# A change to a kernel

A Trainium2 kernel in Tile. Each change is traced through the code before it is run; then its result is given, and at the end why.

## The inputs

From the reference program:

~~~python
D_MODEL = 1024
BATCH = 1
SEQ = 256
DEPTH = 2
HGRN_HEADS = 8
HGRN_EXPAND = 128
HGRN_VDIM = 128
HGRN_KEY_WIDTH = HGRN_HEADS * HGRN_EXPAND
HGRN_VAL_WIDTH = HGRN_HEADS * HGRN_VDIM
HGRN_SCALE = HGRN_EXPAND ** -0.5
CHUNK = 64
F_MIN = 1e-6
CONV_CH = D_MODEL
CONV_K = 3
D_FF = 2816
N_EXPERTS = 8
TOP_K = 2
EPS = 1e-6
N_DENSE = (DEPTH + 1) // 2
N_MOE = DEPTH // 2
IN_SPLITS = (HGRN_KEY_WIDTH, HGRN_KEY_WIDTH, HGRN_VAL_WIDTH, HGRN_VAL_WIDTH,
             CONV_CH, CONV_CH, CONV_CH, D_MODEL, D_MODEL)
IN_WIDTH = sum(IN_SPLITS)
DEPTH_2 = 4
N_MIXERS = 3
N_HYENA = (DEPTH_2 + 2) // 3
N_ATTN = (DEPTH_2 + 1) // 3
N_POOL = DEPTH_2 // 3
HY_ORDER = 2
HY_SHORT = 3
HY_EMB = 33
HY_BANDS = (HY_EMB - 1) // 2
HY_FW = 64
HY_INNER = 2
HY_TARGET = 1e-2
HY_FAST_PCT = 0.3
HY_SLOW_PCT = 1.5
HY_MIN_DECAY = math.log(HY_TARGET) / HY_SLOW_PCT
HY_MAX_DECAY = math.log(HY_TARGET) / HY_FAST_PCT
HEAD_DIM = 64
N_HEADS = D_MODEL // HEAD_DIM
N_KV = N_HEADS // 4
WINDOW = 128
def setup_inputs(seed=0):
    out = dict(first_inputs(seed))
    for name, value in second_inputs(seed + 1).items():
        if name != "x":
            out[name + "_2"] = value
    return out
def setup_inputs(seed=0):
    import zlib
    import numpy as np
    out = dict(_drawn_inputs(seed))
    spreads = {}
    factors = {'lower_bounds': 3.55,
     'norm_mix_2': 2.992,
     'hy_b_in_2': 4.079,
     'hy_conv_b_2': 3.91,
     'hy_f_b1_2': 3.917,
     'hy_f_freq_2': 8.0,
     'at_q_gain_2': 8.0,
     'at_k_gain_2': 8.0,
     'at_sink_2': 8.0,
     'pl_b_2': 3.997,
     'pl_scale_2': 38.231,
     'norm_ffn_2': 4.029,
     'hy_b_out_2': 4.496,
     'rel_table_2': 3.459}
    for name, (base, spread) in spreads.items():
        noise = np.random.default_rng([zlib.crc32(name.encode()), seed]).standard_normal(out[name].shape)
        drawn = base * np.exp(spread * noise) if base else spread * noise
        out[name] = jnp.asarray(drawn.astype(out[name].dtype))
    for name, factor in factors.items():
        out[name] = (out[name] * factor).astype(out[name].dtype)
    return out
~~~

## The kernel

This version passes the check below. Parts that the changes do not touch are left out, as marked.

~~~python
# ... lines 1 to 5 stand in the diff
from concourse import mybir
from concourse.masks import make_identity
from concourse._compat import with_exitstack
F32 = mybir.dt.float32
F32R = mybir.dt.float32r
I32 = mybir.dt.int32
AF = mybir.ActivationFunctionType
ALU = mybir.AluOpType
AX = mybir.AxisListType
P = 128
L = 256
NT = 2
D = 1024
KB = D // P
FF = 2816
FK = FF // P
NE = 8
EPS = 1e-6
F_MIN = 1e-6
HEADS = 8
CHUNK = 64
HGRN_SCALE = 128 ** -0.5
NH = 16
NKV = 4
HD = 64
HALF = 512
NF = 2 * L
FW = 64
EMB = 33
STRIPS = [(c, min(HALF, FF - c)) for c in range(0, FF, HALF)]
VEC_ROWS = [
    ("norm_mix", 16), ("norm_ffn", 16), ("final_norm", 8), ("conv_w", 48),
    ("lower_bounds", 16), ("hgrn_norm_w", 2), ("norm_mix_2", 32), ("norm_ffn_2", 32),
# ... lines 39 to 48 left out
def shape_constants():
# ... lines 50 to 75 left out
    oh = np.zeros((32, 512), f32)
    oh[bucket[ok], np.nonzero(ok)[0]] = 1.0
    c["relhot"] = oh
    c["relmask"] = np.broadcast_to(np.where(ok, 0.0, -1e30).astype(f32), (NH, 512)).copy()
    s = np.arange(P)[:, None]
    tt = np.arange(P)[None, :]
    ms = [(s // 8 == tt // 8) & (s <= tt)]
    for h in (8, 16, 32, 64):
        ms.append((s // (2 * h) == tt // (2 * h)) & (s % (2 * h) < h) & (tt % (2 * h) >= h))
    c["lmask"] = np.stack(ms, 1).astype(np.uint8)
    pm = np.zeros((L, 4, L), np.float64)
    for g, wdw in enumerate((2, 4, 8, 16)):
        r = wdw // 2
        for q in range(L):
            a0, a1 = max(q - r, 0), min(q + r + 1, L)
            pm[a0:a1, g, q] += 1.0 / (a1 - a0)
            pm[q, g, q] -= 1.0
    c["poolm"] = pm.astype(f32)
# ... lines 94 to 98 left out
class Net:
    def __init__(self, ctx, tc, A):
        self.tc, self.nc, self.A = tc, tc.nc, A
        nc = self.nc
        self.cp = ctx.enter_context(tc.tile_pool(name="cp", bufs=1))
        self.wp = ctx.enter_context(tc.tile_pool(name="wp", bufs=1))
        self.ap = ctx.enter_context(tc.tile_pool(name="ap", bufs=1))
        self.sp = ctx.enter_context(tc.tile_pool(name="sp", bufs=1))
# ... lines 107 to 112 stand in the diff
    def big(self, shape, dt=F32):
        return self.ap.tile(shape, dt, tag="A", name=self.nm("A"), bufs=NBIG)
    def key(self, shape, dt=F32):
# ... lines 116 to 135 stand in the diff
    def setup(self):
        nc, cp, A = self.nc, self.cp, self.A
        self.ident = cp.tile([P, P], F32, name="ident")
        make_identity(nc, self.ident)
        self.xs = []
        for h in range(2):
            t = cp.tile([P, NT, HALF], F32, name=f"x{h}")
            nc.sync.dma_start(t, A["x"][0].rearrange("(n p) d -> p n d", p=P)[:, :, h * HALF:(h + 1) * HALF])
            self.xs.append(t)
        raw = self.tmp([P, VEC_N // P, P])
        nc.sync.dma_start(raw, A["vecs"].rearrange("(n p) d -> p n d", p=P))
        self.vecs = cp.tile([P, VEC_N], F32, name="vecs")
        pt = self.tbank()
# ... lines 149 to 151 left out
        self.mhalf = cp.tile([P, 32], F32, name="mhalf")
        nc.gpsimd.memset(self.mhalf, -0.5)
        self.lmask = cp.tile([P, 5, P], mybir.dt.uint8, name="lmask")
        nc.sync.dma_start(self.lmask, A["c_lmask"])
        self.scanm = cp.tile([P, L], F32, name="scanm")
        nc.sync.dma_start(self.scanm, A["c_scanm"])
    def rsqrt(self, out, ss, n, scale):
        nc = self.nc
        v = self.small(n)
        nc.gpsimd.tensor_scalar(v, ss, float(scale), EPS, op0=ALU.mult, op1=ALU.add)
        nc.gpsimd.tensor_tensor(out, v, self.mhalf[:, :n], op=ALU.pow)
    def weights(self, w, kb0, nkb, c0, ncol):
        nc = self.nc
        raw = self.ring([P, 4, HALF])
# ... lines 166 to 168 left out
        for k in range(0, nkb, 2):
            n = min(2, nkb - k)
            hi = self.wp.tile([P, 2, HALF], F32R, tag="wh", name=self.nm("wh"), bufs=NHI)
# ... lines 172 to 177 left out
    def split(self, ps, hi, lo, scale=None):
# ... lines 179 to 185 left out
    def mm3(self, out, ah, al, wh, wl, first, last):
        mm = self.nc.tensor.matmul
        mm(out, ah, wh, start=first, stop=False)
        mm(out, ah, wl, start=False, stop=False)
        mm(out, al, wh, start=False, stop=last)
    def transposed(self, src, hi, lo, kb0, scales=None):
        nc = self.nc
        n = src.shape[2] // P
        for j in range(0, n, 2):
            w = min(2, n - j)
            pt = self.tbank()
            for i in range(w):
                for tt in range(NT):
                    nc.tensor.transpose(pt[:, i * L + tt * P:i * L + (tt + 1) * P],
                                        src[:, tt, (j + i) * P:(j + i + 1) * P], self.ident)
            if scales is None:
                self.split(pt[:, :w * L].rearrange("p (k t) -> p k t", t=L),
                           hi[:, kb0 + j:kb0 + j + w, :], lo[:, kb0 + j:kb0 + j + w, :])
            else:
                for i in range(w):
                    self.split(pt[:, i * L:(i + 1) * L], hi[:, kb0 + j + i, :], lo[:, kb0 + j + i, :],
                               scales(kb0 + j + i))
    def operand(self, n=KB):
        hi = self.big([P, n, L], F32R)
        lo = self.big([P, n, L], F32R)
        return hi, lo
# ... lines 212 to 217 left out
    def rms(self, xs):
        nc = self.nc
        ss = self.small(4)
# ... lines 221 to 229 left out
    def strip(self, act, w, c0, n=HALF, nk=KB, kb_base=0):
        hi, lo = act
        pts = [self.bank() for _ in range(NT)]
        for k0 in range(0, nk, 4):
            nkb = min(4, nk - k0)
            parts = self.weights(w, k0, nkb, c0, n)
            for g in range(0, nkb, 2):
                for tt in range(NT):
                    for k in range(g, min(g + 2, nkb)):
                        kb = k0 + k
                        a, b = self.sl(hi, kb, tt), self.sl(lo, kb, tt)
                        self.mm3(pts[tt][:, :n], a, b, *parts[k], kb == 0, kb == nk - 1)
        return pts
# ... lines 243 to 247 left out
    def ffn(self, gain, w1, w3, w2):
# ... lines 249 to 262 left out
        def down(g, i):
            for h in range(2):
                po = self.strip(g, w2[8 * P * i:], h * HALF, HALF, min(8, FK - 8 * i))
# ... lines 266 to 299 left out
    def hybrid(self, layer):
        nc = self.nc
        A = self.A
# ... lines 303 to 307 left out
        C = self.key([P, HEADS, L])
        K = self.key([P, HEADS, L])
        Q = self.key([P, HEADS, L])
        V = self.key([P, NT, D])
# ... lines 312 to 320 left out
        for s in range(2):
            ps = self.strip(act, w, D + s * HALF)
            z = self.tmp([P, NT, HALF])
            for tt in range(NT):
                nc.scalar.activation(z[:, tt, :], ps[tt], AF.Copy, scale=r[:, tt:tt + 1])
            for j in (0, 2):
                pt = tpair(z, j)
                h = 4 * s + j
                nc.scalar.activation(C[:, h:h + 2, :], v2(pt), AF.Sigmoid)
                nc.scalar.activation(K[:, h:h + 2, :], v2(pt), AF.Sigmoid, scale=-1.0)
            if layer > 0:
                for h in range(4 * s, 4 * s + 4):
                    nc.vector.tensor_scalar(C[:, h, :], C[:, h, :], self.lb1[:, h:h + 1], self.lb[:, h:h + 1],
                                            op0=ALU.mult, op1=ALU.add)
                    nc.vector.tensor_scalar(K[:, h, :], K[:, h, :], self.lb1[:, h:h + 1], None, op0=ALU.mult)
            hs = C[:, 4 * s:4 * s + 4, :]
            nc.vector.tensor_scalar(hs, hs, F_MIN, None, op0=ALU.max)
        for s in range(2):
            hs = C[:, 4 * s:4 * s + 4, :]
            nc.scalar.activation(hs, hs, AF.Ln)
            for h in range(4 * s, 4 * s + 4):
                nc.vector.tensor_tensor_scan(C[:, h, :], self.scanm, C[:, h, :], 0.0, op0=ALU.mult, op1=ALU.add)
        for s in range(2):
            ps = self.strip(act, w, s * HALF)
            q = self.tmp([P, NT, HALF])
            for tt in range(NT):
                nc.scalar.activation(q[:, tt, :], ps[tt], AF.Sigmoid, scale=r[:, tt:tt + 1])
                nc.vector.scalar_tensor_tensor(q[:, tt, :], ps[tt], rq[:, tt:tt + 1], q[:, tt, :],
                                               op0=ALU.mult, op1=ALU.mult)
            for j in (0, 2):
                pt = tpair(q, j)
                nc.scalar.activation(Q[:, 4 * s + j:4 * s + j + 2, :], v2(pt), AF.Copy)
        for s in range(2):
# ... lines 354 to 396 stand in the diff
            b = self.tmp([P, NT, HALF])
            for tt in range(NT):
                nc.scalar.activation(b[:, tt, :], ps[tt], AF.Copy, scale=r[:, tt:tt + 1])
            ps = self.strip(act, w, 6 * D + s * HALF)
# ... lines 401 to 404 left out
            for j in (0, 2):
                pt = v2(tpair(b, j))
                for i in range(2):
                    kb = 4 * s + j + i
                    cw = lambda tap: self.vec("conv_w", layer * 24 + tap * 8 + kb)
                    a = acc[:, j + i, :]
                    nc.scalar.activation(a, pt[:, i, :], AF.Copy, scale=cw(2))
# ... lines 412 to 415 left out
            ps = self.strip(act, w, 5 * D + s * HALF)
            c = self.tmp([P, NT, HALF])
            for tt in range(NT):
                nc.scalar.activation(c[:, tt, :], ps[tt], AF.Copy, scale=r[:, tt:tt + 1])
            for j in (0, 2):
                pt = v2(tpair(c, j))
# ... lines 422 to 427 stand in the diff
            for s in range(2):
                ps = self.strip(act, w, c0 + s * HALF)
                for tt in range(NT):
                    nc.scalar.activation(t[:, tt, s * HALF:(s + 1) * HALF], ps[tt], AF.Sigmoid,
                                         scale=r[:, tt:tt + 1])
        mh, ml = self.operand()
        for h in range(2):
            hs = slice(h * HALF, (h + 1) * HALF)
            pa = self.strip((oh, ol), A["w_proj_hgrn"][layer], h * HALF)
            pb = self.strip((cvh, cvl), A["w_proj_conv"][layer], h * HALF)
            m = self.tmp([P, NT, HALF])
            for tt in range(NT):
                nc.vector.tensor_tensor(m[:, tt, :], pa[tt], ga[:, tt, hs], op=ALU.mult)
                nc.vector.tensor_tensor(gb[:, tt, hs], pb[tt], gb[:, tt, hs], op=ALU.mult)
                nc.vector.tensor_tensor(m[:, tt, :], m[:, tt, :], gb[:, tt, hs], op=ALU.add)
            self.transposed(m, mh, ml, 4 * h)
        for h in range(2):
            po = self.strip((mh, ml), A["w_out"][layer], h * HALF)
# ... lines 446 to 453 stand in the diff
            for tt in range(NT):
                ps = self.tbank()
                for i in range(4):
# ... lines 457 to 468 stand in the diff
        nc.vector.tensor_tensor(zk, zk, k, op=ALU.mult)
        gram(zk, zq, 0)
        for lvl, h in ((1, 8), (2, 16), (3, 32), (4, 64)):
# ... lines 472 to 475 left out
            ref = view(c, 0)[:, :, h - 1:h].to_broadcast([P, nb, h])
            nc.vector.tensor_tensor(view(z, 0), ref, view(c, 0), op=ALU.subtract)
            if h < 64:
                nc.vector.tensor_tensor(view(z, 1), view(c, 1), ref, op=ALU.subtract)
                nc.scalar.activation(z, z, AF.Exp)
            else:
                z2 = self.tmp([P, 4, L])
                ch = lambda t, j: t[:, :, j * CHUNK:(j + 1) * CHUNK]
                tot = lambda j: c[:, :, (j + 1) * CHUNK - 1:(j + 1) * CHUNK].to_broadcast([P, 4, CHUNK])
                nc.vector.tensor_tensor(ch(z2, 0), ch(z, 0), tot(1), op=ALU.add)
                nc.vector.tensor_tensor(ch(z2, 1), tot(1), ch(c, 1), op=ALU.subtract)
# ... lines 487 to 494 left out
            gram(z, z, lvl)
        nc.vector.tensor_tensor(z2[:, :, :P], z2[:, :, :P], k[:, :, :P], op=ALU.mult)
        nc.vector.tensor_tensor(z2[:, :, P:], z2[:, :, P:], q[:, :, P:], op=ALU.mult)
# ... lines 498 to 504 stand in the diff
        nc.sync.dma_start(rw, A["router_w"][0].rearrange("(k p) e -> p k e", p=P))
        rh, rl = self.tmp([P, KB, NE], F32R), self.tmp([P, KB, NE], F32R)
        nc.scalar.activation(rh, rw, AF.Copy)
        nc.vector.tensor_tensor(rl, rw, rh.bitcast(F32), op=ALU.subtract)
        hi, lo = act
        lg = self.small(16).rearrange("p (n e) -> p n e", e=NE)
        iota = self.cp.tile([P, P], F32, name="iota")
        ioti = self.cp.tile([P, P], I32, name="ioti")
        nc.gpsimd.iota(ioti, [[1, P]], base=0, channel_multiplier=0)
        nc.gpsimd.tensor_copy(iota, ioti)
        mask = self.cp.tile([P, NT, NE], F32, name="mask")
        gate = self.cp.tile([P, NT, NE], F32, name="gate")
        ps = self.tbank()
        for tt in range(NT):
            for kb in range(KB):
# ... lines 520 to 524 left out
                nc.tensor.matmul(o, b, rl[:, kb, :], start=False, stop=kb == KB - 1)
        for tt in range(NT):
            l = lg[:, tt, :]
            nc.vector.tensor_scalar(l, ps[:, tt * NE:(tt + 1) * NE], r[:, tt:tt + 1], None, op0=ALU.mult)
            top = self.small(8)
            nc.vector.max(top, l)
            idx = self.small(8, mybir.dt.uint32)
            nc.vector.max_index(idx, top, l)
            idf = self.small(8)
            nc.vector.tensor_copy(idf, idx)
            o0, o1 = self.small(8), self.small(8)
# ... lines 536 to 538 left out
            e = self.small(3)
            nc.vector.tensor_tensor(e[:, 0:1], top[:, 1:2], top[:, 0:1], op=ALU.subtract)
# ... lines 541 to 559 left out
        for tt in range(NT):
# ... lines 561 to 564 left out
    def moe(self):
        nc, A = self.nc, self.A
        r = self.rms(self.xs)
        gain = lambda kb: self.vec("norm_ffn", 8 + kb)
# ... lines 569 to 578 left out
        ps = self.tbank()
        for tt in range(NT):
# ... lines 581 to 628 left out
    def expert(self, e, xh, xl, new, pt, r, gate):
        nc, A = self.nc, self.A
        w1, w3, w2 = A["expert_w1"][0][e], A["expert_w3"][0][e], A["expert_w2"][0][e]
        def strip(ps, ah, al, w, c0, n, nk, first=True, last=True):
            for k0 in range(0, nk, 4):
                nkb = min(4, nk - k0)
                parts = self.weights(w, k0, nkb, c0, n)
                for k in range(nkb):
                    kb = k0 + k
                    self.mm3(ps[:, :n], ah[:, kb, :], al[:, kb, :], *parts[k], first and kb == 0, last and kb == nk - 1)
        def up(strips):
            g2 = self.big([P, 2, 8, P], F32R)
            for c0, n in strips:
# ... lines 642 to 646 left out
                tp = self.tbank()
# ... lines 648 to 650 left out
                self.split(tp[:, :n].rearrange("p (k t) -> p k t", t=P), g2[:, 0, kb:kb + m, :], g2[:, 1, kb:kb + m, :])
            return g2
        po = []
        def down(g2, i):
            if not po:
                po.extend(self.bank() for _ in range(2))
            for h in range(2):
                strip(po[h], g2[:, 0], g2[:, 1], w2[8 * P * i:], h * HALF, HALF, min(8, FK - 8 * i), i == 0, i == 2)
# ... lines 659 to 664 left out
        for h in range(2):
            yh, yl = self.tmp([P, HALF], F32R), self.tmp([P, HALF], F32R)
            self.split(po[h], yh, yl, gate)
            for tt in range(NT):
                ps = self.tbank()
# ... lines 670 to 682 left out
    def broadcast(self, row):
        n = row.shape[0]
        t = self.tmp([P, n])
        self.nc.sync.dma_start(t, row.unsqueeze(0).to_broadcast([P, n]))
# ... lines 687 to 693 stand in the diff
        nc.sync.dma_start(self.idft, A["c_idft"].rearrange("(n p) f -> p n f", p=P))
    def sine(self, h, ps, b, fr):
        nc = self.nc
        a, n = self.tmp([FW, L]), self.tmp([FW, L])
        nc.vector.tensor_scalar(a, ps, b, fr, op0=ALU.add, op1=ALU.mult)
        magic = 1.5 * 2.0 ** 23
        nc.vector.tensor_scalar(n, a, 1.0 / (2.0 * math.pi), magic, op0=ALU.mult, op1=ALU.add)
        nc.vector.tensor_scalar(n, n, -magic, None, op0=ALU.add)
        c1 = 6.28125
        c2 = float(np.float32(0.0019340515136718750))
        c3 = 2.0 * math.pi - c1 - c2
        for c in (c1, c2, c3):
            nc.vector.scalar_tensor_tensor(a, n, -c, a, op0=ALU.mult, op1=ALU.add)
        pi = 3.1415925
        nc.vector.tensor_scalar(a, a, -pi, pi, op0=ALU.max, op1=ALU.min)
# ... lines 709 to 716 stand in the diff
        nc.sync.dma_start(w1, A["hy_f_w1_2"][s])
        wi = self.tmp([FW, 2, FW])
        nc.sync.dma_start(wi, A["hy_f_wi_2"][s].rearrange("j a b -> a j b"))
        row = self.tmp([4, FW])
        nc.sync.dma_start(row[0:1, :], A["hy_f_b1_2"][s:s + 1, :])
        nc.sync.dma_start(row[1:3, :], A["hy_f_bi_2"][s])
        nc.sync.dma_start(row[3:4, :], A["hy_f_freq_2"][s:s + 1, :])
        tp = self.tbank()
        nc.tensor.transpose(tp[:FW, :4], row, self.ident[:4, :4])
        cols = self.small(4)
        nc.vector.tensor_copy(cols[:FW], tp[:FW, :4])
        h = self.tmp([FW, L])
        ps = self.tbank()
        nc.tensor.matmul(ps[:FW, :L], w1, zt, start=True, stop=True)
        self.sine(h, ps[:FW, :L], cols[:FW, 0:1], cols[:FW, 3:4])
        for j in range(2):
            ps = self.tbank()
            nc.tensor.matmul(ps[:FW, :L], wi[:, j, :], h, start=True, stop=True)
            h = self.tmp([FW, L])
            self.sine(h, ps[:FW, :L], cols[:FW, 1 + j:2 + j], cols[:FW, 3:4])
        ones = self.small(1)
        nc.gpsimd.memset(ones, 1.0)
        K = [[self.key([P, NT, D]) for _ in range(2)] for _ in range(2)]
        inv = self.cp.tile([P, 16], F32, name=self.nm("inv"))
        for ch in range(2):
            cs = slice(ch * HALF, (ch + 1) * HALF)
            dec = self.ring([P, NT, HALF])
            nc.sync.dma_start(dec, A["c_decay"].rearrange("(n p) c -> p n c", p=P)[:, :, cs])
            for o in range(2):
                w3 = self.ring([FW, 2, HALF])
                nc.sync.dma_start(w3, A["hy_f_w3_2"][s].rearrange("k (d o c) -> k d o c", d=2, o=2)[:, :, o, cs])
                eo = []
                pn = self.tbank()
                for tt in range(NT):
                    f = self.tmp([P, 2, HALF])
                    for d in range(2):
                        ps = self.bank()
# ... lines 754 to 759 left out
                    nc.vector.tensor_tensor(t[:, 1, :], f[:, 0, :], f[:, 1, :], op=ALU.subtract)
                    eo.append(t)
# ... lines 762 to 766 left out
                sums = self.small(16)
                nc.vector.tensor_copy(sums, pn[:, :16])
                nc.vector.tensor_reduce(inv[:, o * 8 + ch * 4:o * 8 + ch * 4 + 4],
                                        sums.rearrange("p (t i d) -> p i t d", t=2, d=2), axis=AX.XY, op=ALU.add)
                for ri in range(2):
                    for fb in range(2):
                        ps = self.bank()
                        for tt in range(NT):
                            f0 = ri * L + fb * P
                            nc.tensor.matmul(ps, dft[:, tt, f0:f0 + P], eo[tt][:, ri, :], start=tt == 0,
                                             stop=tt == NT - 1)
                        nc.scalar.activation(K[o][ri][:, fb, cs], ps, AF.Copy)
        nc.vector.reciprocal(inv, inv)
        return K, inv
    def hyena(self, i, s, filt):
        nc, A = self.nc, self.A
# ... lines 783 to 789 stand in the diff
            for tt in range(NT):
                x = self.xs[h][:, tt, :]
                nc.gpsimd.tensor_tensor(x, x, bo[:, h * HALF:(h + 1) * HALF], op=ALU.add)
        def project(c0):
            out = self.big([P, KB, L])
            for st in range(2):
                ps = self.strip(act, w, c0 + st * HALF)
                p = self.tmp([P, NT, HALF])
                for tt in range(NT):
                    nc.scalar.activation(p[:, tt, :], ps[tt], AF.Copy, scale=r[:, tt:tt + 1])
                for j in range(0, 4, 2):
                    pt = self.tbank()
# ... lines 802 to 806 left out
                    for q in range(2):
                        kb = 4 * st + j + q
                        cb = c0 // P + kb
                        tap = lambda n: self.vec("hy_conv_w_2", s * 72 + n * 24 + cb)
                        nc.scalar.activation(pb[:, q, :], pt[:, q * L:(q + 1) * L], AF.Identity,
                                             bias=self.vec("hy_b_in_2", s * 24 + cb))
                        y = out[:, kb, :]
                        nc.vector.tensor_scalar(y, pb[:, q, :], tap(1), self.vec("hy_conv_b_2", s * 24 + cb),
# ... lines 815 to 817 left out
                        nc.vector.scalar_tensor_tensor(y[:, :L - 1], pb[:, q, 1:], tap(2), y[:, :L - 1],
                                                       op0=ALU.mult, op1=ALU.add)
            return out
# ... lines 821 to 828 stand in the diff
            for h in range(2):
                for j in range(0, 4, 2):
                    kb = 4 * h + j
                    zz = z[:, kb:kb + 2, :]
                    nc.vector.tensor_tensor(zz, zz, gate[:, kb:kb + 2, :], op=ALU.mult)
                    if o == 1:
                        self.split(zz, zh[:, kb:kb + 2, :], zl[:, kb:kb + 2, :])
        for h in range(2):
            po = self.strip((zh, zl), A["hy_w_out_2"][s], h * HALF)
            for tt in range(NT):
                x = self.xs[h][:, tt, :]
                nc.vector.tensor_tensor(x, x, po[tt], op=ALU.add)
    def long_conv(self, o, h, s, z, K, inv):
        nc = self.nc
        zt = self.tmp([P, NT, HALF])
        for tt in range(NT):
            pt = self.tbank()
            for q in range(4):
# ... lines 847 to 853 stand in the diff
                ps = self.bank()
                f0 = ri * L + fb * P
                for tt in range(NT):
# ... lines 857 to 876 stand in the diff
                nc.vector.scalar_tensor_tensor(zz, ps[:, q * L:(q + 1) * L],
                                               inv[:, o * 8 + kb + q:o * 8 + kb + q + 1], zz,
                                               op0=ALU.mult, op1=ALU.add)
    def rel_bias(self):
        nc, A = self.nc, self.A
# ... lines 882 to 887 left out
        ps = self.tbank()
        nc.tensor.matmul(ps[:NH, :], tab, hot, start=True, stop=True)
        row = self.tmp([NH, 512])
        nc.vector.tensor_tensor(row, ps[:NH, :], msk, op=ALU.add)
        line = self.dp.tile([NH, 512], F32, name="relline")
# ... lines 893 to 899 stand in the diff
    def attention(self, i, line):
        nc, A = self.nc, self.A
        r = self.rms(self.xs)
        act = self.normed(lambda kb: self.vec("norm_mix_2", i * 8 + kb))
        w = A["at_w_qkv_2"][0]
        anti = self.cp.tile([P, P], F32, name="anti")
        nc.sync.dma_start(anti, A["c_anti"])
        sink = self.small(NH)
        nc.sync.dma_start(sink, A["at_sink_2"][0].unsqueeze(0).to_broadcast([P, NH]))
        def head_norm(dst, ps, tt, nh, mul):
            sq = self.tmp([P, nh, HD])
            p3 = ps.rearrange("p (h d) -> p h d", d=HD)
            nc.scalar.activation(sq, p3, AF.Square, scale=r[:, tt:tt + 1])
            ss, rn = self.small(nh), self.small(nh)
            nc.vector.tensor_reduce(ss, sq, axis=AX.X, op=ALU.add)
            self.rsqrt(rn, ss, nh, 1.0 / HD)
            if mul != 1.0:
                nc.gpsimd.tensor_scalar(rn, rn, mul, None, op0=ALU.mult)
            nc.vector.scalar_tensor_tensor(dst, p3, r[:, tt:tt + 1], rn.unsqueeze(2).to_broadcast([P, nh, HD]),
# ... lines 919 to 930 stand in the diff
                for tt in range(NT):
                    nc.tensor.transpose(pt[:, q * L + tt * P:q * L + (tt + 1) * P],
# ... lines 933 to 945 stand in the diff
                    for tt in range(NT):
                        nc.tensor.matmul(pt[:, q * L + tt * P:q * L + (tt + 1) * P],
# ... lines 948 to 954 stand in the diff
                for tt in range(NT):
                    lt = self.tmp([P, 4, L])
                    pq = [self.bank() for _ in range(2)]
                    for pr in range(2):
                        for q in range(2):
                            pb = slice(q * HD, (q + 1) * HD)
                            nc.tensor.matmul(pq[q][:, pr * L:(pr + 1) * L], qT[pb, 2 * gg + pr, tt * P:(tt + 1) * P],
                                             kT[pb, kv, :], start=True, stop=True)
# ... lines 963 to 966 left out
                    m, nm, es, den = (self.small(4) for _ in range(4))
                    sk = sink[:, 4 * kv:4 * kv + 4]
                    nc.vector.tensor_reduce(m, lt, axis=AX.X, op=ALU.max)
                    nc.vector.tensor_tensor(m, m, sk, op=ALU.max)
                    nc.vector.tensor_scalar(nm, m, -1.0, None, op0=ALU.mult)
                    nc.vector.tensor_tensor(es, sk, m, op=ALU.subtract)
                    nc.scalar.activation(es, es, AF.Exp)
                    for q in range(4):
                        nc.scalar.activation(lt[:, q, :], lt[:, q, :], AF.Exp, bias=nm[:, q:q + 1],
# ... lines 976 to 978 left out
                    po = self.tbank()
                    for pr in range(2):
                        pt = self.bank()
# ... lines 982 to 986 left out
                        nc.scalar.activation(pT, pt.rearrange("p (k t) -> p k t", t=P), AF.Copy)
                        for q in range(2):
                            hh = 2 * pr + q
                            for sb in range(2):
                                nc.tensor.matmul(po[:, hh * HD:(hh + 1) * HD], pT[:, 2 * q + sb, :],
                                                 V[:, sb, kv * HD:(kv + 1) * HD], start=sb == 0, stop=sb == 1)
# ... lines 993 to 998 stand in the diff
                    for tt in range(NT):
                        nc.tensor.matmul(pt[:, q * L + tt * P:q * L + (tt + 1) * P],
                                         o[:, tt, (j + q) * P:(j + q + 1) * P], anti, start=True, stop=True)
                kb = 4 * st + j
                self.split(pt.rearrange("p (k t) -> p k t", t=L), oh[:, kb:kb + 2, :], ol[:, kb:kb + 2, :])
        for h in range(2):
            po = self.strip((oh, ol), A["at_w_o_2"][0], h * HALF)
            for tt in range(NT):
                x = self.xs[h][:, tt, :]
                nc.vector.tensor_tensor(x, x, po[tt], op=ALU.add)
    def pool(self, i):
        nc, A = self.nc, self.A
        r = self.rms(self.xs)
        pm = self.ring([P, NT, 4, L])
        nc.sync.dma_start(pm, A["c_poolm"].rearrange("(n p) g t -> p n g t", p=P))
# ... lines 1014 to 1016 left out
        dh, dl = self.operand()
        for h in range(2):
            xn = self.tmp([P, NT, HALF])
            for tt in range(NT):
                nc.scalar.activation(xn[:, tt, :], self.xs[h][:, tt, :], AF.Copy, scale=r[:, tt:tt + 1])
            for j in (0, 2):
                ps = self.bank()
                for q in range(2):
                    kb = 4 * h + j + q
                    for tt in range(NT):
                        nc.tensor.matmul(ps[:, q * L:(q + 1) * L], xn[:, tt, (j + q) * P:(j + q + 1) * P],
                                         pm[:, tt, kb // 2, :], start=tt == 0, stop=tt == NT - 1)
                for q in range(2):
                    kb = 4 * h + j + q
                    self.split(ps[:, q * L:(q + 1) * L], dh[:, kb, :], dl[:, kb, :],
                               self.vec("norm_mix_2", i * 8 + kb))
# ... lines 1033 to 1036 left out
        for h in range(2):
            parts = self.weights(w, 4 * h, 4, 0, L)
            for tt in range(NT):
                ps = self.bank()
# ... lines 1041 to 1049 left out
    def run(self, out, stages):
        nc, A = self.nc, self.A
        self.setup()
        self.lower_bound()
        gain = lambda name, i: (lambda kb: self.vec(name, i * 8 + kb))
        for st in stages:
            if st == "hybrid0":
                self.hybrid(0)
            elif st == "ffn0":
                self.ffn(gain("norm_ffn", 0), A["dense_w1"][0], A["dense_w3"][0], A["dense_w2"][0])
            elif st == "hybrid1":
# ... lines 1061 to 1067 stand in the diff
            elif st == "hyena0":
                self.hyena(0, 0, self.f0 if "moe" in stages else self.filters(0))
            elif st == "hyena1":
                self.hyena(3, 1, self.f1 if "attn" in stages else self.filters(1))
# ... lines 1072 to 1078 stand in the diff
            elif st.startswith("ffn2_"):
                i = int(st[5:])
# ... lines 1081 to 1092 stand in the diff
          "expert_w1", "expert_w3", "expert_w2", "final_norm", "hy_w_in_2", "hy_f_w1_2", "hy_f_b1_2", "hy_f_wi_2",
          "hy_f_bi_2", "hy_f_w3_2", "hy_f_freq_2", "hy_w_out_2", "hy_b_out_2", "at_w_qkv_2", "at_sink_2",
          "at_w_o_2", "rel_table_2", "pl_w_2", "pl_b_2", "pl_scale_2", "ff_w_gate_2", "ff_w_up_2", "ff_w_down_2"]
@with_exitstack
def tile_kernel(ctx: ExitStack, tc: tile.TileContext, A, out, stages=STAGES):
    Net(ctx, tc, A).run(out, stages)
def arrays_of(inputs):
    arrays = {n: np.ascontiguousarray(inputs[n]) for n in DIRECT}
    rows = []
    for n, c in VEC_ROWS:
        a = np.asarray(inputs[n]).reshape(-1)
        if a.size == HD:
            a = np.concatenate([a, a])
        rows.append(a.reshape(c, P))
    rows.append(np.zeros((VEC_N - VEC_USED, P), np.float32))
# ... lines 1108 to 1111 left out
def kernel(**inputs):
    import concourse.bacc as bacc
    from concourse.bass_utils import run_bass_kernel_spmd
    nc = bacc.Bacc("TRN2", target_bir_lowering=False, num_devices=1)
    arrays = arrays_of(inputs)
    A = {n: nc.dram_tensor(f"in_{n}_dram", a.shape, mybir.dt.from_np(a.dtype), kind="ExternalInput").ap()
         for n, a in arrays.items()}
    out = nc.dram_tensor("out_0_dram", (1, L, D), F32, kind="ExternalOutput").ap()
# ... lines 1120 to 1123 left out
~~~

## The check

Each version is built for the chip and then run in the instruction-level simulator with its race detector on. The run must end, and the outputs must be finite and agree with the reference within bounds. A version can fail by a data race, a semaphore race, a deadlock, NaN or inf, wrong values, a read of memory that it has not written, or a refusal by the build. The simulator fills memory that was never written with NaN and refuses most reads of bytes that still belong to an earlier tile. Tile gives a tile its slot at its first write; tiles of one tag take their slots in the order in which the code first writes them, while other ready work may be reordered; a deadlock over slots is found when the kernel is built.

## Change 1, to the kernel above

~~~diff
--- before.py
+++ after.py
@@ -1,5 +1,5 @@
 import math
-from contextlib import ExitStack
+from contextlib import ExitStack, contextmanager
 import numpy as np
 import concourse.bass as bass
 import concourse.tile as tile
@@ -107,6 +107,8 @@
         self.dp = ctx.enter_context(tc.tile_pool(name="dp", bufs=1, space=bass.MemoryType.DRAM))
         self.pm = ctx.enter_context(tc.tile_pool(name="pm", bufs=1, space=bass.MemoryType.PSUM))
         self.uid = 0
+        self.side = False
+        self.dft = None
     def nm(self, s):
         self.uid += 1
         return f"{s}_{self.uid}"
@@ -116,20 +118,26 @@
         return self.ap.tile(shape, dt, tag="K", name=self.nm("K"), bufs=4)
     def ring(self, shape, dt=F32):
         return self.wp.tile(shape, dt, tag="wr", name=self.nm("wr"), bufs=NRAW)
-    def after(self, ins, gate):
-        self.tc.add_manual_dep(ins.ins if hasattr(ins, "ins") else ins, gate,
-                               mybir.DependencyInfo(mybir.DependencyClass.NoSync, mybir.DependencyReason.DATA),
-                               reason="order")
+    @contextmanager
+    def on_side(self):
+        was, self.side = self.side, True
+        yield
+        self.side = was
     def tmp(self, shape, dt=F32):
         if math.prod(shape[1:]) <= HALF:
-            return self.sp.tile(shape, dt, tag="U", name=self.nm("U"), bufs=NTMP2)
-        return self.sp.tile(shape, dt, tag="T", name=self.nm("T"), bufs=NTMP)
+            tag, bufs = ("SU", NSIDE2) if self.side else ("U", NTMP2)
+        else:
+            tag, bufs = ("S", NSIDE) if self.side else ("T", NTMP)
+        return self.sp.tile(shape, dt, tag=tag, name=self.nm(tag), bufs=bufs)
     def small(self, n, dt=F32):
         return self.sp.tile([P, n], dt, tag="s", name=self.nm("s"), bufs=24)
     def bank(self):
-        return self.pm.tile([P, HALF], F32, tag="mm", name=self.nm("mm"), bufs=6)
+        if self.side:
+            return self.tbank()
+        return self.pm.tile([P, HALF], F32, tag="mm", name=self.nm("mm"), bufs=4)
     def tbank(self):
-        return self.pm.tile([P, HALF], F32, tag="tp", name=self.nm("tp"), bufs=2)
+        tag = "fl" if self.side else "tp"
+        return self.pm.tile([P, HALF], F32, tag=tag, name=self.nm(tag), bufs=2)
     def vec(self, name, i=0, n=1):
         o = VEC_OFF[name] + i
         return self.vecs[:, o:o + n]
@@ -354,43 +362,10 @@
             ps = self.strip(act, w, 2 * D + s * HALF)
             for tt in range(NT):
                 nc.scalar.activation(V[:, tt, s * HALF:(s + 1) * HALF], ps[tt], AF.Copy, scale=r[:, tt:tt + 1])
-        S01 = self.big([P, NT, HEADS, P])
-        nc.gpsimd.memset(S01, 0.0)
-        self.S = [S01[:, 0], S01[:, 1], self.big([P, HEADS, P])]
-        for g in range(2):
-            self.scores(C, K, Q, g)
-        G = self.big([P, NT, D])
-        for s in range(2):
-            ps = self.strip(act, w, 3 * D + s * HALF)
-            for tt in range(NT):
-                gs = G[:, tt, s * HALF:(s + 1) * HALF]
-                nc.scalar.activation(gs, ps[tt], AF.Sigmoid, scale=r[:, tt:tt + 1])
-                nc.vector.scalar_tensor_tensor(gs, ps[tt], r[:, tt:tt + 1], gs, op0=ALU.mult, op1=ALU.mult)
-        oh, ol = self.operand()
-        for g in range(2):
-            o = self.tmp([P, NT, HALF])
-            for tt in range(NT):
-                po = self.bank()
-                for i in range(4):
-                    h = 4 * g + i
-                    ob = po[:, i * P:(i + 1) * P]
-                    vs = lambda n: V[:, n, h * P:(h + 1) * P]
-                    if tt == 0:
-                        nc.tensor.matmul(ob, self.S[0][:, h, :], vs(0), start=True, stop=True)
-                    else:
-                        nc.tensor.matmul(ob, self.S[1][:, h, :], vs(1), start=True, stop=False)
-                        nc.tensor.matmul(ob, self.S[2][:, h, :], vs(0), start=False, stop=True)
-                sq = self.tmp([P, 4, P])
-                po3 = po.rearrange("p (h v) -> p h v", v=P)
-                nc.scalar.activation(sq, po3, AF.Square)
-                ss, ro = self.small(4), self.small(4)
-                nc.vector.tensor_reduce(ss, sq, axis=AX.X, op=ALU.add)
-                self.rsqrt(ro, ss, 4, 1.0 / P)
-                ot = o[:, tt, :].rearrange("p (h v) -> p h v", v=P)
-                nc.vector.tensor_tensor(ot, po3, ro.unsqueeze(2).to_broadcast([P, 4, P]), op=ALU.mult)
-                gs = G[:, tt, g * HALF:(g + 1) * HALF]
-                nc.vector.tensor_tensor(o[:, tt, :], o[:, tt, :], gs, op=ALU.mult)
-            self.transposed(o, oh, ol, 4 * g, lambda kb: self.vec("hgrn_norm_w", layer))
+        S = []
+        with self.on_side():
+            for g in range(2):
+                S.append(self.scores(C, K, Q, g))
         cvh, cvl = self.operand()
         for s in range(2):
             ps = self.strip(act, w, 4 * D + s * HALF)
@@ -422,6 +397,16 @@
                 nc.vector.tensor_tensor(acc[:, j:j + 2, :], acc[:, j:j + 2, :], pt, op=ALU.mult)
                 kb = 4 * s + j
                 self.split(acc[:, j:j + 2, :], cvh[:, kb:kb + 2, :], cvl[:, kb:kb + 2, :])
+        G = self.key([P, NT, D])
+        for s in range(2):
+            ps = self.strip(act, w, 3 * D + s * HALF)
+            for tt in range(NT):
+                gs = G[:, tt, s * HALF:(s + 1) * HALF]
+                nc.scalar.activation(gs, ps[tt], AF.Sigmoid, scale=r[:, tt:tt + 1])
+                nc.vector.scalar_tensor_tensor(gs, ps[tt], r[:, tt:tt + 1], gs, op0=ALU.mult, op1=ALU.mult)
+        oh, ol = self.operand()
+        with self.on_side():
+            self.recurrence_out(S, V, G, oh, ol, self.vec("hgrn_norm_w", layer))
         ga = self.key([P, NT, D])
         gb = self.key([P, NT, D])
         for t, c0 in ((ga, 7 * D), (gb, 8 * D)):
@@ -446,8 +431,37 @@
             for tt in range(NT):
                 x = self.xs[h][:, tt, :]
                 nc.vector.tensor_tensor(x, x, po[tt], op=ALU.add)
+    def recurrence_out(self, S, V, G, oh, ol, gain):
+        nc = self.nc
+        for g in range(2):
+            o = self.tmp([P, NT, HALF])
+            for tt in range(NT):
+                po = self.bank()
+                for i in range(4):
+                    h = 4 * g + i
+                    ob = po[:, i * P:(i + 1) * P]
+                    vs = lambda n: V[:, n, h * P:(h + 1) * P]
+                    if tt == 0:
+                        nc.tensor.matmul(ob, S[g][0][:, i, :], vs(0), start=True, stop=True)
+                    else:
+                        nc.tensor.matmul(ob, S[g][1][:, i, :], vs(1), start=True, stop=False)
+                        nc.tensor.matmul(ob, S[g][2][:, i, :], vs(0), start=False, stop=True)
+                sq = self.tmp([P, 4, P])
+                po3 = po.rearrange("p (h v) -> p h v", v=P)
+                nc.scalar.activation(sq, po3, AF.Square)
+                ss, ro = self.small(4), self.small(4)
+                nc.vector.tensor_reduce(ss, sq, axis=AX.X, op=ALU.add)
+                self.rsqrt(ro, ss, 4, 1.0 / P)
+                ot = o[:, tt, :].rearrange("p (h v) -> p h v", v=P)
+                nc.vector.tensor_tensor(ot, po3, ro.unsqueeze(2).to_broadcast([P, 4, P]), op=ALU.mult)
+                gs = G[:, tt, g * HALF:(g + 1) * HALF]
+                nc.vector.tensor_tensor(o[:, tt, :], o[:, tt, :], gs, op=ALU.mult)
+            self.transposed(o, oh, ol, 4 * g, lambda kb: gain)
     def scores(self, C, K, Q, g):
         nc = self.nc
+        s01 = self.tmp([P, NT, 4, P])
+        nc.gpsimd.memset(s01, 0.0)
+        S = [s01[:, 0], s01[:, 1], self.tmp([P, 4, P])]
         hs = slice(4 * g, 4 * g + 4)
         c, k, q = C[:, hs, :], K[:, hs, :], Q[:, hs, :]
         def gram(lhs, rhs, lvl):
@@ -457,12 +471,12 @@
                     tb = slice(tt * P, (tt + 1) * P)
                     nc.tensor.matmul(ps[:, i * P:(i + 1) * P], lhs[:, i, tb], rhs[:, i, tb], start=True, stop=True)
                 m = self.lmask[:, lvl, :].unsqueeze(1).to_broadcast([P, 4, P])
-                nc.vector.copy_predicated(self.S[tt][:, hs, :], m, ps.rearrange("p (h t) -> p h t", t=P))
+                nc.vector.copy_predicated(S[tt], m, ps.rearrange("p (h t) -> p h t", t=P))
         d = self.tmp([P, 4, L])
         c8 = c.rearrange("p h (b j) -> p (h b) j", j=8)
         mid = c8[:, :, 3:4].to_broadcast([P, 4 * L // 8, 8])
         nc.vector.tensor_tensor(d.rearrange("p h (b j) -> p (h b) j", j=8), c8, mid, op=ALU.subtract)
-        zq, zk = self.tmp([P, 4, L]), self.tmp([P, 4, L])
+        zq, zk = self.tmp([P, 4, L]), d
         nc.scalar.activation(zq, d, AF.Exp)
         nc.scalar.activation(zk, d, AF.Exp, scale=-1.0)
         nc.vector.tensor_tensor(zq, zq, q, op=ALU.mult)
@@ -498,7 +512,8 @@
         ps = self.tbank()
         for i in range(4):
             nc.tensor.matmul(ps[:, i * P:(i + 1) * P], z2[:, i, :P], z2[:, i, P:], start=True, stop=True)
-        nc.scalar.activation(self.S[2][:, hs, :], ps.rearrange("p (h t) -> p h t", t=P), AF.Copy)
+        nc.scalar.activation(S[2], ps.rearrange("p (h t) -> p h t", t=P), AF.Copy)
+        return S
     def route(self, r, act):
         nc, A, cp = self.nc, self.A, self.sp
         rw = self.tmp([P, KB, NE])
@@ -687,7 +702,7 @@
         return t
     def dft_consts(self):
         nc, cp, A = self.nc, self.cp, self.A
-        t = self.ring([P, 2, 4 * L])
+        t = self.cp.tile([P, 2, 4 * L], F32, name="dft")
         self.dft = t[:, 0].rearrange("p (n f) -> p n f", n=NT)
         self.idft = t[:, 1].rearrange("p (n f) -> p n f", n=4)
         nc.sync.dma_start(self.dft, A["c_dft"].rearrange("(n p) f -> p n f", p=P))
@@ -709,8 +724,9 @@
         nc.scalar.activation(h, a, AF.Sin)
     def filters(self, s):
         nc, A = self.nc, self.A
-        dft = self.ring([P, NT, NF])
-        nc.sync.dma_start(dft, A["c_dft"].rearrange("(n p) f -> p n f", p=P))
+        if self.dft is None:
+            self.dft_consts()
+        dft = self.dft
         zt = self.tmp([EMB, L])
         nc.sync.dma_start(zt, A["c_zt"])
         w1 = self.tmp([EMB, FW])
@@ -783,7 +799,6 @@
         r = self.rms(self.xs)
         act = self.normed(lambda kb: self.vec("norm_mix_2", i * 8 + kb))
         K, inv = filt
-        self.dft_consts()
         w = A["hy_w_in_2"][s]
         bo = self.broadcast(A["hy_b_out_2"][s])
         for h in range(2):
@@ -821,8 +836,9 @@
         z = project(2 * D)
         zh = zl = None
         for o in range(2):
-            for h in range(2):
-                self.long_conv(o, h, s, z, K, inv)
+            with self.on_side():
+                for h in range(2):
+                    self.long_conv(o, h, s, z, K, inv)
             gate = project(o * D)
             if o == 1:
                 zh, zl = self.operand()
@@ -847,7 +863,7 @@
                 nc.tensor.transpose(pt[:, q * P:(q + 1) * P], z[:, 4 * h + q, tt * P:(tt + 1) * P], self.ident)
             nc.scalar.activation(zt[:, tt, :], pt, AF.Copy)
         cs = slice(h * HALF, (h + 1) * HALF)
-        Y = self.big([P, 4, HALF])
+        Ys = []
         for fb in range(2):
             pz = []
             for ri in range(2):
@@ -857,20 +873,21 @@
                     nc.tensor.matmul(ps, self.dft[:, tt, f0:f0 + P], zt[:, tt, :], start=tt == 0, stop=tt == NT - 1)
                 pz.append(ps)
             kr, ki = K[o][0][:, fb, cs], K[o][1][:, fb, cs]
-            t = self.tmp([P, 2, HALF])
-            nc.vector.tensor_tensor(Y[:, fb, :], pz[0], kr, op=ALU.mult)
-            nc.vector.tensor_tensor(t[:, 0, :], pz[1], ki, op=ALU.mult)
-            nc.vector.tensor_tensor(Y[:, 2 + fb, :], pz[0], ki, op=ALU.mult)
-            nc.vector.tensor_tensor(t[:, 1, :], pz[1], kr, op=ALU.mult)
-            nc.vector.tensor_tensor(Y[:, fb, :], Y[:, fb, :], t[:, 0, :], op=ALU.subtract)
-            nc.vector.tensor_tensor(Y[:, 2 + fb, :], Y[:, 2 + fb, :], t[:, 1, :], op=ALU.add)
+            Y, t0, t1 = self.tmp([P, 2, HALF]), self.tmp([P, HALF]), self.tmp([P, HALF])
+            Ys.append(Y)
+            nc.vector.tensor_tensor(Y[:, 0, :], pz[0], kr, op=ALU.mult)
+            nc.vector.tensor_tensor(t0, pz[1], ki, op=ALU.mult)
+            nc.vector.tensor_tensor(Y[:, 1, :], pz[0], ki, op=ALU.mult)
+            nc.vector.tensor_tensor(t1, pz[1], kr, op=ALU.mult)
+            nc.vector.tensor_tensor(Y[:, 0, :], Y[:, 0, :], t0, op=ALU.subtract)
+            nc.vector.tensor_tensor(Y[:, 1, :], Y[:, 1, :], t1, op=ALU.add)
         for j in range(0, 4, 2):
             ps = self.bank()
             kb = 4 * h + j
             for q in range(2):
                 for fb in range(4):
-                    nc.tensor.matmul(ps[:, q * L:(q + 1) * L], Y[:, fb, (j + q) * P:(j + q + 1) * P],
-                                     self.idft[:, fb, :], start=fb == 0, stop=fb == 3)
+                    nc.tensor.matmul(ps[:, q * L:(q + 1) * L],
+                                     Ys[fb % 2][:, fb // 2, (j + q) * P:(j + q + 1) * P], self.idft[:, fb, :], start=fb == 0, stop=fb == 3)
             for q in range(2):
                 zz = z[:, kb + q, :]
                 nc.vector.tensor_scalar(zz, zz, self.vec("hy_f_bias_2", s * 16 + o * 8 + kb + q), None, op0=ALU.mult)
@@ -893,7 +910,7 @@
         nc.sync.dma_start(line, row)
         return line
     def bias_of(self, line, g):
-        t = self.ring([P, 4, 384])
+        t = self.big([P, 4, 384])
         base = line[4 * g:4 * g + 4, :]
         self.nc.sync.dma_start(t, bass.AP(tensor=base.tensor, offset=base.offset, ap=[[1, P], [512, 4], [1, 384]]))
         return t
@@ -919,12 +936,13 @@
                                            op0=ALU.mult, op1=ALU.mult)
         ps = self.strip(act, w, NH * HD)
         kn = self.tmp([P, NT, NKV, 2, HD])
-        V = self.big([P, NT, NKV * HD])
+        kv_tile = self.big([P, 6, L])
+        kT = kv_tile[:, :4, :]
+        V = kv_tile[:, 4:, :]
         for tt in range(NT):
             head_norm(kn[:, tt, :, 0, :], ps[tt][:, :L], tt, NKV, 1.0)
             nc.vector.tensor_copy(kn[:, tt, :, 1, :], kn[:, tt, :, 0, :])
             nc.scalar.activation(V[:, tt, :], ps[tt][:, L:], AF.Copy, scale=r[:, tt:tt + 1])
-        kT = self.big([P, NKV, L])
         for j in (0, 2):
             pt = self.tbank()
             for q in range(2):
@@ -933,13 +951,13 @@
                                         kn[:, tt, j + q, :, :].rearrange("p a d -> p (a d)"), self.ident)
             nc.scalar.activation(kT[:, j:j + 2, :], pt.rearrange("p (k t) -> p k t", t=L), AF.Copy,
                                  scale=self.vec("at_k_gain_2"))
-        oh, ol = self.operand()
+        qTs = self.big([P, KB, L])
         for st in range(2):
             ps = self.strip(act, w, st * HALF)
             qn = self.tmp([P, NT, HALF])
             for tt in range(NT):
                 head_norm(qn[:, tt, :].rearrange("p (h d) -> p h d", d=HD), ps[tt], tt, 8, HD ** -0.5)
-            qT = self.big([P, 4, L])
+            qT = qTs[:, 4 * st:4 * st + 4, :]
             for j in (0, 2):
                 pt = self.tbank()
                 for q in range(2):
@@ -948,7 +966,10 @@
                                          qn[:, tt, (j + q) * P:(j + q + 1) * P], anti, start=True, stop=True)
                 nc.scalar.activation(qT[:, j:j + 2, :], pt.rearrange("p (k t) -> p k t", t=L), AF.Copy,
                                      scale=self.vec("at_q_gain_2"))
-            o = self.big([P, NT, HALF])
+        os = self.big([P, NT, D])
+        for st in range(2):
+            qT = qTs[:, 4 * st:4 * st + 4, :]
+            o = os[:, :, st * HALF:(st + 1) * HALF]
             for gg in range(2):
                 kv = 2 * st + gg
                 bias = self.bias_of(line, kv)
@@ -993,6 +1014,8 @@
                     nc.vector.tensor_tensor(o[:, tt, gg * L:(gg + 1) * L].rearrange("p (h d) -> p h d", d=HD),
                                             po[:, :L].rearrange("p (h d) -> p h d", d=HD),
                                             den.unsqueeze(2).to_broadcast([P, 4, HD]), op=ALU.mult)
+            if st == 0:
+                oh, ol = self.operand()
             for j in (0, 2):
                 pt = self.tbank()
                 for q in range(2):
@@ -1061,7 +1084,8 @@
                 self.hybrid(1)
             elif st == "moe":
                 if "hyena0" in stages:
-                    self.f0 = self.filters(0)
+                    with self.on_side():
+                        self.f0 = self.filters(0)
                 self.moe()
             elif st == "final":
                 self.final_norm()
@@ -1072,7 +1096,8 @@
             elif st == "attn":
                 line = self.rel_bias()
                 if "hyena1" in stages:
-                    self.f1 = self.filters(1)
+                    with self.on_side():
+                        self.f1 = self.filters(1)
                 self.attention(1, line)
             elif st == "pool":
                 self.pool(2)
@@ -1081,12 +1106,14 @@
                 self.ffn(gain("norm_ffn_2", i), A["ff_w_gate_2"][i], A["ff_w_up_2"][i], A["ff_w_down_2"][i])
         for h in range(2):
             nc.sync.dma_start(out[0].rearrange("(n p) d -> p n d", p=P)[:, :, h * HALF:(h + 1) * HALF], self.xs[h])
-NBIG = 7
-NTMP = 5
+NRAW = 4
+NHI = 4
+NLO = 3
+NBIG = 6
+NTMP = 3
 NTMP2 = 5
-NRAW = 5
-NHI = 4
-NLO = 4
+NSIDE = 4
+NSIDE2 = 2
 STAGES = ["hybrid0", "ffn0", "hybrid1", "moe", "final", "hyena0", "ffn2_0", "attn", "ffn2_1", "pool", "ffn2_2",
           "hyena1", "ffn2_3"]
 DIRECT = ["x", "w_in", "w_proj_hgrn", "w_proj_conv", "w_out", "dense_w1", "dense_w3", "dense_w2", "router_w",
~~~

### Trace

1. The diff, hunk by hunk.
- Import: adds `contextmanager`.
- `Net.__init__`: adds `self.side`, `self.dft`.
- Helpers: `after` goes, `on_side` comes. `tmp` picks S/SU or T/U. `bank` drops to 4 "mm" slots, and on the side it uses "fl" (2), as does `tbank`.
- `hybrid`: the S tiles leave tag A. `scores` runs on the side, G moves to tag K after the conv, and the output part moves to `recurrence_out` on the side.
- `scores`: its own `s01` and third tile; `zk` is now `d`.
- DFT constants: one `cp` tile, shared by `filters` and `hyena`.
- `long_conv`: Y becomes two [P,2,512] tiles plus `t0`, `t1`; runs on the side.
- Attention: bias in tag A, `kT` and `V` in one tile, `qTs`, `os`, late `operand`.
- `run`: `filters` on the side.
- Constants: NRAW 4, NHI 4, NLO 3, NBIG 6, NTMP 3, NTMP2 5, NSIDE 4, NSIDE2 2.

2. PSUM banks. mm 4 + tp 2 + fl 2 = 8 banks of 2 KiB. The Trainium skill's page "PSUM — Partial Sum Buffer" gives 8 banks per partition, so this fits exactly.

3. SBUF change per partition. A falls 8 KiB, wr 8, T about 8, the low ring 4. The new DFT tile adds 8, S adds 4 × 4 = 16, SU adds 2 × 2 = 4. The net is about 0 KiB, so space is not a new problem.

4. Hybrid, tag K with 4 slots. C, K, Q, V fill it. G waits for one of C, K, Q, which end with `scores` g=1. `ga` and `gb` take the other two, and V stays until `recurrence_out`. Four are live at most, and the scores need none of the new ones. The chain ends.

5. Hybrid, tag A with 6 slots. `act` 2, `cvh, cvl` 2, `oh, ol` 2 make 6. `mh, ml` take the slots of `act`, whose last reads are the gate strips before them. These hold.

6. `scores`, tag S with 4 slots. In g=1, `s01` of g=0 and of g=1 are held, and `d` and `zq` make 4. After `gram(zk, zq, 0)` both are dead. At h = 64 `z` and `z2` need two. Where `z` is taken is left out, but one per level fits. Is `zk = d` safe? `zq` reads `d` first, then `activation(zk, d, ...)` rewrites it in place at the same elements. Tile tracks that write-after-read on the same tile.

7. `recurrence_out`, tag SU with 2 slots. The third S tile is [P,4,P], 512 elements, so it goes to SU; g=0 and g=1 hold both slots. `sq` is also 512 elements. Can it get one? `S[0][2]` is last read by the tt=1 matmuls of g=0. These write the second "fl" bank and do not read `sq`, so they can be scheduled ahead. Then `S[0][2]` is released and `sq` of tt=0 proceeds; `sq` of tt=1 follows its reduce. No cycle there.

8. Can the third matmul operand still be uninitialised? `activation(S[2], ...)` writes all 512 columns, and `memset(s01, 0.0)` covers both masked tiles before `copy_predicated`. Written before read.

9. `filters` on the side, from `run`: stage "moe" with "hyena0" in `stages` gives `with self.on_side(): self.f0 = self.filters(0)`. Each small tile by `math.prod(shape[1:]) <= HALF`:
- `zt` [33,256]: 256, SU.
- `w1` [33,64]: 64, SU.
- `wi` [64,2,64]: 128, SU.
- `row` [4,64]: 64, SU.
- `h`, and in `sine` the tiles `a`, `n`, each [64,256]: 256, SU.

With 2 SU slots, `zt` and `w1` take both. The write of `wi` waits for one of them. Both are released only by `nc.tensor.matmul(ps[:FW, :L], w1, zt, ...)`.

10. Can that matmul run first? Its `ps` is `self.tbank()`, tag "fl" on the side. The earlier tile of that tag is `tp`, first written by `nc.tensor.transpose(tp[:FW, :4], row, ...)`. That needs `row`, which needs an SU slot after `wi`. Tiles of "fl" are first written in code order, so `ps` waits for `tp`, `tp` for `row`, `row` and `wi` for a slot of `zt` or `w1`, and these for `ps`. The cycle closes.

11. Does the failure depend on the order inside "fl"? Suppose `ps` went first. `wi` is written before any `a` or `n`, and `matmul(ps, wi, ...)` reads it at j = 0 and j = 1. The first `sine` must finish before j = 0, and `scalar_tensor_tensor(a, n, -c, a, ...)` needs `a` and `n` alive together. That makes `wi`, `a`, `n`: 3 live tiles in 2 slots. No schedule satisfies this. Formerly `U` had 5 slots, which covered `wi`, `a`, `n`, `h`.

12. Rest of `filters`. `pn` holds one "fl" bank from its first matmul, and each `ps` uses the other in turn, so it can proceed. `eo` holds two S slots and `f` one; lines 762 to 766 are left out.

13. `long_conv`. `zt`, `Y` and `Y` take 3 of 4 S slots. `t0`, `t1` fill SU and free at the end of each `fb`. `pz` takes both "fl" banks, released before the next pair. The map `Ys[fb % 2][:, fb // 2]` gives fb 0,1 the real halves and 2,3 the imaginary ones, matching the old `Y[:, fb]`, `Y[:, 2 + fb]`.

14. Attention, tag A. `act` is free after the q strips. `kv_tile`, `qTs`, `os`, `oh`, `ol` and one bias make 6. The bias tile of 4 × 384 × 4 = 6 KiB fits the 8 KiB slot.

15. Weighing. Banks, space, hybrid, long convolution and attention hold on the printed lines. The side `filters` needs at least three SU tiles at once with `NSIDE2 = 2`, on every schedule and in the default stages. The forecast is that the scheduler finds no way forward for these slots when the kernel is built, so the change ends in a deadlock before anything is simulated.

Verdict before the run: it deadlocks (chance of passing: 3 in 100).

### Result

The version deadlocked.

~~~text
DeadlockException: Deadlock detected!
Tile SU_1098_6179 (needed by I-6180, InstDMACopy from kernel.py::735) is waiting for a slot of tag 'SU' of pool 'sp' (bufs=2); all of that tag's slots are held by SU_1096_6175, SU_1097_6177.
Tile wr_1152_6361 (needed by I-6362, InstDMACopy from kernel.py::763) is waiting for a slot of tag 'wr' of pool 'wp' (bufs=4); all of that tag's slots are held by wr_1120_6235, wr_1121_6237, wr_1136_6298, wr_1151_6359.
If the tiles on a line above must be live at the same time, raise bufs= for their tag or give some of them another tag.
  line 1147, in kernel: with tile.TileContext(nc) as tc:
~~~

## Trying a fix

Steps 9 to 11 found it: SU_1096 is `zt`, SU_1097 `w1`, and the waiting SU_1098 is `wi`, with `bufs=2`. The wr line, with its own `bufs=4`, is downstream: wr_1152 is a later `w3`. Packing constants and `h` in one S tile leaves SU to `a`, `n`.

~~~diff
--- before.py
+++ after.py
@@ -728,11 +728,12 @@
             self.dft_consts()
         dft = self.dft
-        zt = self.tmp([EMB, L])
+        pk = self.tmp([FW, 3, L])
+        zt = pk[:EMB, 0, :]
         nc.sync.dma_start(zt, A["c_zt"])
-        w1 = self.tmp([EMB, FW])
+        w1 = pk[:EMB, 1, :FW]
         nc.sync.dma_start(w1, A["hy_f_w1_2"][s])
-        wi = self.tmp([FW, 2, FW])
+        wi = pk[:, 1, FW:3 * FW].rearrange("p (j b) -> p j b", j=2)
         nc.sync.dma_start(wi, A["hy_f_wi_2"][s].rearrange("j a b -> a j b"))
-        row = self.tmp([4, FW])
+        row = pk[:4, 1, 3 * FW:]
         nc.sync.dma_start(row[0:1, :], A["hy_f_b1_2"][s:s + 1, :])
         nc.sync.dma_start(row[1:3, :], A["hy_f_bi_2"][s])
@@ -742,5 +743,5 @@
         cols = self.small(4)
         nc.vector.tensor_copy(cols[:FW], tp[:FW, :4])
-        h = self.tmp([FW, L])
+        h = pk[:, 2, :]
         ps = self.tbank()
         nc.tensor.matmul(ps[:FW, :L], w1, zt, start=True, stop=True)
@@ -749,5 +750,4 @@
             ps = self.tbank()
             nc.tensor.matmul(ps[:FW, :L], wi[:, j, :], h, start=True, stop=True)
-            h = self.tmp([FW, L])
             self.sine(h, ps[:FW, :L], cols[:FW, 1 + j:2 + j], cols[:FW, 3:4])
         ones = self.small(1)
~~~

The packed tile has 768 elements per partition, so it takes one of four S slots, and no pool grows. Only `a` and `n` need SU. Each `h` is read by its matmul before `sine` rewrites it, an order that Tile tracks. The packed tile is dead before `f` and `eo` fill S. The main risk is a second deadlock in the expert code, where `NBIG` fell and many lines are left out. Chance of passing: 74 in 100.

The patched version passed the check.

The pass confirms that the packed tile ends the SU deadlock and that no left-out expert line hid a second one. The patched version was not run on a chip. The patch cures the fault. It gives up one S slot for as long as `pk` is live, and the rotation of `h`: each `h` now overwrites the one before it. The try was wrong to say that the packed tile is dead before `f` and `eo` fill S. The last `h` is the input that the products with `w3` need. Those products stand in left-out lines and fill `f` for every `ch` and `o`, so `pk` stays live until the last of them. If the `eo` tiles are in S, as step 12 takes them to be, `pk`, two `eo` tiles and one `f` fill all four S slots. The side banks and side slots stay as the change set them. No other place needs mending.

## Why change 1 failed

The rule that decides the case is the stated one: a tag has `bufs` slots, and its tiles are first written in the order in which the code writes them. Within one tag, a tile whose first write comes later in the code cannot take a slot ahead of one whose first write comes earlier.

Before the change these lines were protected by tag U, whose `NTMP2 = 5` slots held the four inputs together and later `wi`, `a`, `n` and `h`. `on_side()` sent the same tiles to a tag with `NSIDE2 = 2`.

On a chip. The build stops while the instructions are being ordered, so no program exists and nothing reaches a chip.

The trace in hindsight. The forecast was right. Steps 9 and 10 decided it: they name the two holders and the waiting tile as the message does, and close the cycle. Step 11 holds independently, by a count of tiles that must be live together.

Steps 5, 6 and 12 rest partly on left-out lines: where `acc`, `z` and the `eo` tiles are taken. The patched version keeps the code that steps 4 to 7, 13 and 14 examine, so its pass settles their slot doubts in the check. The trace did not foresee the blocked wr tiles, which only follow from the SU cycle.

To carry over. When a helper is moved to a smaller slot pool by a mode switch, list every tile it then takes by the size rule, and compare those that must be live together, inputs loaded up front included, with the new `bufs`.
